# A change to a kernel

A Trainium2 kernel in Tile. Each change is traced through the code before it is run; then its result is given, and at the end why.

## The inputs

From the reference program:

~~~python
D_MODEL = 2048
BATCH = 1
SEQ = 256
DEPTH = 2
D_FOURIER = D_MODEL // 2
FOURIER_GROUPS = 8
FOURIER_GROUP_DIM = D_FOURIER // FOURIER_GROUPS
V_HEAD_DIM = 128
D_ATTN = D_MODEL // 2
N_HEADS = D_ATTN // V_HEAD_DIM
QK_NOPE_DIM = 128
QK_ROPE_DIM = 64
QK_HEAD_DIM = QK_NOPE_DIM + QK_ROPE_DIM
Q_LORA_RANK = D_MODEL // 4
KV_LORA_RANK = D_MODEL // 8
D_MIX = D_FOURIER + D_ATTN
IN_SPLITS = (D_FOURIER, D_FOURIER, Q_LORA_RANK, KV_LORA_RANK, QK_ROPE_DIM, D_ATTN)
D_IN = sum(IN_SPLITS)
ROPE_THETA = 10000.0
Q_BLOCK = 128
NORM_EPS = 1e-6
DEEPNORM_ALPHA = (2 * DEPTH) ** 0.25
DEEPNORM_BETA = (8 * DEPTH) ** -0.25
EPS = 1e-6
POOL_WINDOWS = (2, 4, 8, 16)
POOL_GROUPS = len(POOL_WINDOWS)
POOL_WIDTH = D_MODEL // 2
POOL_GC = POOL_WIDTH // POOL_GROUPS
DSA_HEADS = 16
DSA_HEAD_DIM = 64
DSA_WIDTH = DSA_HEADS * DSA_HEAD_DIM
IDX_HEADS = 16
IDX_DIM = 64
DSA_MAX_TOPK = 256
SWA_Q_HEADS = 32
SWA_KV_HEADS = 4
SWA_HEAD_DIM = 64
SWA_WIDTH = SWA_Q_HEADS * SWA_HEAD_DIM
def setup_inputs(seed=0):
    out = dict(first_inputs(seed))
    for name, value in second_inputs(seed + 1).items():
        if name != "x":
            out[name + "_2"] = value
    return out
def setup_inputs(seed=0):
    import zlib
    import numpy as np
    out = dict(_drawn_inputs(seed))
    spreads = {}
    factors = {'b_ada': 4.751,
     'q_norm': 8.0,
     'w_q_b': 3.031,
     'kv_norm': 8.0,
     'even_norm_2': 3.85,
     'even_pool_scale_2': 8.0,
     'even_q_gain_2': 8.0,
     'even_k_gain_2': 8.0,
     'odd_norm_2': 8.0,
     'odd_q_gain_2': 8.0,
     'odd_k_gain_2': 8.0,
     'odd_sinks_2': 34.63}
    for name, (base, spread) in spreads.items():
        noise = np.random.default_rng([zlib.crc32(name.encode()), seed]).standard_normal(out[name].shape)
        drawn = base * np.exp(spread * noise) if base else spread * noise
        out[name] = jnp.asarray(drawn.astype(out[name].dtype))
    for name, factor in factors.items():
        out[name] = (out[name] * factor).astype(out[name].dtype)
    return out
~~~

## The kernel

This version passes the check below. Parts that the changes do not touch are left out, as marked.

~~~python
import math
from contextlib import ExitStack
import numpy as np
import concourse.bass as bass
import concourse.tile as tile
from concourse import mybir
from concourse._compat import with_exitstack
F32 = mybir.dt.float32
F32R = mybir.dt.float32r
I32 = mybir.dt.int32
AF = mybir.ActivationFunctionType
ALU = mybir.AluOpType
# ... lines 13 to 16 left out
D = 2048
KC = 16
# ... lines 19 to 21 left out
ALPHA = 4.0 ** 0.25
TWO_PI = 2.0 * math.pi
C1 = 6.28125
# ... lines 25 to 44 stand in the diff
        return psd.tile([128, 512], F32, tag="d", name="pd")
    def PS():
        return pss.tile([128, 512], F32, tag="s", name="ps")
# ... lines 48 to 54 stand in the diff
        return ap.rearrange("p (a b) -> p a b", a=2)
    ident = const.tile([128, 128], F32, name="ident")
    nc.sync.dma_start(ident, a["k_ident"])
    ones = const.tile([128, 128], F32, name="ones")
    v.memset(ones, 1.0)
    x = [const.tile([128, D], F32, name=f"x{t}") for t in range(2)]
# ... lines 61 to 63 left out
    c_act = const.tile([128, KC], F32, name="c_act")
    c_raw = const.tile([128, KC], F32, name="c_raw")
# ... lines 66 to 73 left out
    for nm, r0, n in rows:
        sc.dma_start(prow[r0:r0 + n, :], a[nm].rearrange("l (k p) -> (l k) p", p=128))
    for i, nm in enumerate(("even_q_gain_2", "even_k_gain_2", "odd_q_gain_2", "odd_k_gain_2")):
        for h in range(2):
            sc.dma_start(prow[52 + i:53 + i, 64 * h:64 * h + 64], a[nm])
    cc2 = const.tile([128, 2, 128], F32, name="cc2")
# ... lines 80 to 83 left out
    pt = PT()
# ... lines 85 to 97 left out
    for j, off in ((0, 0.25), (1, 0.0)):
# ... lines 99 to 109 left out
    sc.activation(ct, c_raw, AF.Tanh, scale=0.5)
    v.scalar_tensor_tensor(ct, ct, 1.0, c_raw, op0=ALU.add, op1=ALU.mult)
    v.tensor_scalar(c_act, ct, 0.5, None, op0=ALU.mult)
    def split(hi, lo, src, scale=None):
        if scale is None:
            sc.activation(hi, src, AF.Copy)
            v.tensor_sub(lo, src, f(hi))
        else:
            sc.activation(hi, src, AF.Copy, scale=scale)
            v.scalar_tensor_tensor(lo, src, scale, f(hi), op0=ALU.mult, op1=ALU.subtract)
    def rsqrt(val, n, name="rs"):
# ... lines 121 to 130 left out
        r = small(n, name)
        v.tensor_scalar(r, u, -0.125, None, op0=ALU.mult)
        return r
    def mean_rstd(s, n, count):
        val = small(n, "mv")
# ... lines 136 to 152 stand in the diff
            return [(raw[:, :kb - ka, :n], wv[:, k0 + ka:k0 + kb, c0:c0 + n])]
        return src
    def natural(h, src, ks, n, pick=None, nn=None):
        ps = [PD() for _ in range(2)]
        nn = nn or n
        nk = len(ks)
        for kk, m, hi, lo in stream(src, nk, n):
            for t in range(2):
                for j in range(m):
                    hh, hlo = h(ks[kk + j])
                    wh, wl = hi[:, j, :n], lo[:, j, :n]
# ... lines 164 to 172 left out
    def transposed(h, src, ks, n):
        nb = n // 128
        ps = [PD() for _ in range(nb)]
        nk = len(ks)
        for kk, m, hi, lo in stream(src, nk, n):
            for c in range(nb):
                for j in range(m):
                    hh, hlo = h(ks[kk + j])
                    wh, wl = hi[:, j, c * 128:(c + 1) * 128], lo[:, j, c * 128:(c + 1) * 128]
                    st, en = kk + j == 0, kk + j == nk - 1
                    o = ps[c][:, :S]
                    pe.matmul(out=o, lhsT=wh, rhs=hh, start=st, stop=False)
                    pe.matmul(out=o, lhsT=wh, rhs=hlo, start=False, stop=False)
                    pe.matmul(out=o, lhsT=wl, rhs=hh, start=False, stop=en)
        return [p[:, :S] for p in ps]
    def mm3(o, l, r, first=True, last=True):
        pe.matmul(out=o, lhsT=l[0], rhs=r[0], start=first, stop=False)
        pe.matmul(out=o, lhsT=l[0], rhs=r[1], start=False, stop=False)
        pe.matmul(out=o, lhsT=l[1], rhs=r[0], start=False, stop=last)
    def gate2(dst, src):
# ... lines 193 to 216 stand in the diff
        val = small(1, "val")
        v.tensor_scalar(val, mv[:, 1:2], EPS, None, op0=ALU.add)
        return mv, rsqrt(val, 1)
    def bn_tile():
        return sm.tile([128, 4, 6], F32, tag="bn", name="bn", bufs=4)
    class Split:
# ... lines 223 to 226 left out
        def __call__(self, k):
            i, j = divmod(k, self.per)
            if i not in self.t:
# ... lines 230 to 259 stand in the diff
                v.bn_stats(out=st[:, cb, :], in_=x[t][:, cb * 512:(cb + 1) * 512])
# ... lines 261 to 302 stand in the diff
                    for t in range(2):
                        if first:
                            P[key, t] = B(name="p" + key)[:, :w]
                            sc.activation(P[key, t], ps[t], AF.Copy)
                        else:
                            v.tensor_add(P[key, t], ps[t], P[key, t])
                else:
                    for c in range(4):
                        i, j = divmod(key + c, 2)
                        if first and j == 0:
                            P["z", i] = B(name="z")
                        dst = P["z", i][:, j * 256:(j + 1) * 256]
                        if first:
# ... lines 316 to 321 stand in the diff
                    cqT, ckT, krT = mla_prep(l, P)
                if kind == "t":
# ... lines 324 to 361 stand in the diff
        qst = {}
        for t in range(2):
            qr = rope(ps[t].rearrange("p (h c) -> p h c", c=64), t, 8)
            for hh in range(2):
                stk = B(F32R, "qst").rearrange("p (h s c) -> p h s c", h=4, s=2)
                qv = qr[:, hh * 256:(hh + 1) * 256].rearrange("p (h c) -> p h c", c=64)
                sc.activation(stk[:, :, 0, :], qv, AF.Copy)
                v.tensor_sub(stk[:, :, 1, :], qv, f(stk[:, :, 0, :]))
                qst[t, hh] = stk
# ... lines 371 to 381 left out
        scale = 1.0 / math.sqrt(192.0)
        for hp in range(4):
# ... lines 384 to 404 left out
            po = PT()
            pos_ = []
            for j in range(2):
                hs = slice(j * 256, (j + 1) * 256)
                ps = PS()
                for t in range(2):
                    o = ps[:, t * 256:(t + 1) * 256]
                    tt = slice(j * 256 + t * 128, j * 256 + t * 128 + 128)
                    mm3(o, (qn[0][:, tt], qn[1][:, tt]), (kn[0][:, hs], kn[1][:, hs]), last=False)
                    pe.matmul(out=o, lhsT=qrT[hp][:, tt], rhs=krT[:, 0:256], start=False, stop=False)
                    pe.matmul(out=o, lhsT=qrT[hp][:, tt], rhs=krT[:, 256:512], start=False, stop=True)
                mx = small(2, "mx")
# ... lines 417 to 462 stand in the diff
            mv, rs = stats_ln(t, st[t])
            for cb in range(4):
                xs = x[t][:, cb * 512:(cb + 1) * 512]
                v.scalar_tensor_tensor(xs, xs, mv[:, 0:1], lng[cb], op0=ALU.subtract, op1=ALU.mult)
                v.scalar_tensor_tensor(xs, xs, rs, lnb[cb], op0=ALU.mult, op1=ALU.add)
    def rope(src, t, nh):
        q = B(name="rq")[:, :nh * 64]
        s = B(name="rs")[:, :nh * 64]
        q3 = q.rearrange("p (h c) -> p h c", c=32)
        s3 = s.rearrange("p (h c) -> p h c", c=64)
        cb = cosb[t][:, None, :]
# ... lines 474 to 479 left out
    def mla_prep(l, P):
# ... lines 481 to 485 left out
        rs = mean_rstd(ss, 4, 1.0)
# ... lines 487 to 497 left out
        for dst, key, n, col in ((cqT, "cq", 4, 32 + 4 * l), (ckT, "ckr", 2, 40 + 2 * l)):
            for j2 in range(0, n, 2):
# ... lines 500 to 503 left out
                for j in range(2):
                    hh, hl = dst(j2 + j)
                    split(hh, hl, pt[:, j * 256:(j + 1) * 256], scale=pcol[:, col + j2 + j:col + j2 + j + 1])
        krT = B(F32R, "krT")
        pt = PT()
# ... lines 509 to 513 left out
    def bias_tables():
        rb = B(name="rb")[0:32, 0:32]
        oh = [B(name="oh")[0:32, 0:384] for _ in range(2)]
# ... lines 517 to 519 left out
        pt = PT()
        pe.matmul(out=pt[0:32, 0:384], lhsT=rb, rhs=oh[0], start=True, stop=True)
        tab = [B(name="tab")[0:32, 0:384] for _ in range(2)]
        v.tensor_copy(tab[0], pt[0:32, 0:384])
        v.tensor_add(tab[1], tab[0], oh[1])
        d = [dram.tile([128, 16, 384], F32, name="bt0"), dram.tile([128, 32, 384], F32, name="bt1")]
        for i, n in ((0, 16), (1, 32)):
# ... lines 527 to 537 stand in the diff
        sc.activation(sq, src, AF.Square, scale=0.125)
        ss = small(nh, "hs")
        v.tensor_reduce(out=ss, in_=sq.rearrange("p (h c) -> p h c", c=64), axis=AX.X, op=ALU.add)
        rs = mean_rstd(ss, nh, 1.0)
        v.tensor_tensor(out=out, in0=src.rearrange("p (h c) -> p h c", c=64), in1=rs[:, :, None].to_broadcast([128, nh, 64]), op=ALU.mult)
    def pair_attention(qT, kT, vv, bias, sinks, po):
        mxs = small(4, "pmx")
        ls = []
        for e in range(2):
            r = slice(64 * e, 64 * e + 64)
            ps = PS()
            for t in (1, 0):
                o = ps[:, (1 - t) * 256:(1 - t) * 256 + 256]
# ... lines 551 to 557 stand in the diff
                                       op0=ALU.add, op1=ALU.max, accum_out=mxs[:, 2 * e + j:2 * e + j + 1])
            ls.append(lg)
        nm = small(4, "pnm")
        v.tensor_scalar(nm, mxs, -1.0, None, op0=ALU.mult)
        su = small(4, "psu")
        for e in range(2):
            for j, w in ((0, 256), (1, 128)):
                seg = slice(256 * j, 256 * j + w)
                i = 2 * e + j
                sc.activation(ls[e][:, seg], ls[e][:, seg], AF.Exp, bias=nm[:, i:i + 1], accum_out=su[:, i:i + 1])
        if sinks is not None:
            es = small(4, "es")
            v.tensor_tensor(out=v2(es), in0=v2(nm), in1=sinks[:, :, None].to_broadcast([128, 2, 2]), op=ALU.add)
            sc.activation(es, es, AF.Exp)
# ... lines 572 to 594 stand in the diff
            r = slice(64 * e, 64 * e + 64)
            v.scalar_tensor_tensor(tmp[r, :], po[r, e * 256:(e + 1) * 256], 0.5, g[r, :], op0=ALU.mult, op1=ALU.mult)
        split(y[0], y[1], tmp)
    def rms_rows(ss):
        s2 = small(2, "s2")
        v.tensor_reduce(out=s2, in_=ss, axis=AX.X, op=ALU.add)
        rs = mean_rstd(s2, 2, float(D))
        rr = const.tile([128, 2], F32, name="rr", tag="rr")
        v.tensor_copy(rr, rs)
        pt = PT()
# ... lines 605 to 611 left out
    def small_diag():
        return sm.tile([128, 128], F32, tag="dg", name="dg", bufs=2)
    def hT_from_x(hT, k4, col):
        for j2 in (0, 2):
# ... lines 616 to 620 left out
            for j in range(2):
                k = 4 * k4 + j2 + j
                hh, hl = hT(k)
# ... lines 624 to 628 left out
        ps = transposed(h, wsrc(w, 0, c0, 512), list(range(16)), 512)
# ... lines 630 to 635 left out
        pt = PT()
# ... lines 637 to 640 left out
    def out_proj(yT, w, ks, emit):
        for cb in range(4):
            def src(raw, ka, kb, cb=cb):
                wv = w.rearrange("(k p) n -> p k n", p=128)
                return [(raw[:, 0:kb - ka, :], wv[:, ks[ka]:ks[ka] + kb - ka, cb * 512:(cb + 1) * 512])]
            ps = natural(yT, src, ks, 512)
            emit(cb, ps)
    def even(ss):
        w = a["even_w_in_2"][0]
        hT = Split(16, 2, "hT")
        for k4 in range(4):
            hT_from_x(hT, k4, 0)
        rr, rb = rms_rows(ss)
        ks = list(range(16))
        wv = w.rearrange("(k p) n -> p k n", p=128)
# ... lines 656 to 658 left out
                dq[t, i] = B(name="dq")
        def src2(raw, ka, kb):
            return [(raw[:, 0:kb - ka, 0:280], wv[:, ka:kb, 2920:3200]), (raw[:, 0:kb - ka, 280:360], wv[:, ka:kb, 5248:5328])]
        ps = natural(hT, src2, ks, 360)
        kn, vv, iw = [], [[], []], []
        for t in range(2):
            r = rr[:, t:t + 1]
            sc.activation(dq[t, 1][:, 360:512], ps[t][:, 0:152], AF.Copy, scale=r)
            kk = B(name="dk")
            sc.activation(kk[:, 0:64], ps[t][:, 152:216], AF.Copy, scale=r)
            ik2 = ps[t][:, None, 280:344].to_broadcast([128, 2, 64])
            sc.activation(kk[:, 128:256].rearrange("p (z c) -> p z c", z=2), ik2, AF.Copy, scale=r)
            v2_ = ps[t][:, None, 216:280].to_broadcast([128, 2, 64])
            vt = B(F32R, "dv")
            vh, vl = vt[:, 0:128], vt[:, 128:256]
            sc.activation(vh.rearrange("p (z c) -> p z c", z=2), v2_, AF.Copy, scale=r)
            v.scalar_tensor_tensor(vl.rearrange("p (z c) -> p z c", z=2), v2_, r, f(vh).rearrange("p (z c) -> p z c", z=2), op0=ALU.mult, op1=ALU.subtract)
            vv[t] = (vh, vl)
            it = iw_t[t]
            v.tensor_scalar(it, ps[t][:, 344:360], r, 1.0 / 32.0, op0=ALU.mult, op1=ALU.mult)
            v.tensor_scalar(it, it, r, None, op0=ALU.mult)
            iw.append(it)
            head_norm(kk[:, 0:64], 1, kk[:, 64:128].rearrange("p (h c) -> p h c", c=64))
            v.tensor_copy(kk[:, 0:64], kk[:, 64:128])
            kn.append(kk)
        pt = qT_from(kn, 0)
        kTt = (B(F32R, "kTh"), B(F32R, "kTl"))
        split(kTt[0][:, 0:256], kTt[1][:, 0:256], pt[:, 0:256], scale=pcol[:, 53:54])
        split(kTt[0][:, 256:512], kTt[1][:, 256:512], pt[:, 256:512])
        kT = tuple(z[:, 0:256] for z in kTt)
        ikT = tuple(z[:, 256:512] for z in kTt)
        score = idx_t
        first = True
        for blk in range(2):
            ps = transposed(hT, wsrc(w, 0, 4224 + blk * 512, 512), ks, 512)
            for c in range(4):
                iq = (B(F32R, "iqh")[:, 0:256], B(F32R, "iql")[:, 0:256])
                split(iq[0], iq[1], ps[c])
                for e in range(2):
                    h = blk * 8 + c * 2 + e
                    r = slice(64 * e, 64 * e + 64)
                    p = PS()
                    for t in (1, 0):
                        mm3(p[:, (1 - t) * 256:(1 - t) * 256 + 256], tuple(z[r, t * 128:(t + 1) * 128] for z in iq), tuple(z[r, :] for z in ikT))
                    rl = B(name="relu")
                    sc.activation(rl[:, 0:384], p[:, 0:384], AF.Relu)
                    for t, seg in ((1, slice(0, 256)), (0, slice(256, 384))):
                        if first:
                            v.scalar_tensor_tensor(score[:, seg], rl[:, seg], iw[t][:, h:h + 1], cmask[:, seg], op0=ALU.mult, op1=ALU.add)
                        else:
                            v.scalar_tensor_tensor(score[:, seg], rl[:, seg], iw[t][:, h:h + 1], score[:, seg], op0=ALU.mult, op1=ALU.add)
                    first = False
        for seg in (slice(0, 256), slice(256, 384)):
# ... lines 712 to 718 left out
        for i, c0, n in ((0, 2048, 512), (1, 2560, 360)):
            ps = natural(hT, wsrc(w, 0, c0, n), ks, n)
            src = []
            for t in range(2):
                sc.activation(dq[t, i][:, 0:n], ps[t], AF.Copy, scale=rr[:, t:t + 1])
                head_norm(dq[t, i], 8, dq[t, i].rearrange("p (h c) -> p h c", c=64))
                src.append(dq[t, i])
            for j2 in (0, 2):
                pt = qT_from(src, j2)
                z = (B(F32R, "qTh"), B(F32R, "qTl"))
                split(z[0], z[1], pt, scale=qg8[:, 0:1])
                qT[i * 2 + j2 // 2] = z
        yT = Split(16, 2, "yT")
        G = {}
        gates_T(hT, w, 3200, rb, G, 4)
        gates_T(hT, w, 3712, rb, G, 6)
        for hq in range(4):
# ... lines 736 to 768 stand in the diff
            for t in range(2):
                z = (B(F32R, "pih"), B(F32R, "pil"))
                split(z[0], z[1], ps[t], scale=rr[:, t:t + 1])
                pin.append(z)
            gates_T(hT, w, 1024 + blk * 512, rb, G, 2 * blk)
            for gg in range(2):
                g = 2 * blk + gg
                pt = PT()
                for cc in range(2):
                    o = pt[:, cc * 256:(cc + 1) * 256]
                    cols = slice((2 * gg + cc) * 128, (2 * gg + cc + 1) * 128)
                    for t in range(2):
                        band = pm[2 * t + g // 2][:, (g % 2) * 256:(g % 2) * 256 + 256]
                        for i in range(2):
                            pe.matmul(out=o, lhsT=pin[t][i][:, cols], rhs=band, start=(t == 0 and i == 0), stop=(t == 1 and i == 1))
                pl = B(name="pool")
                v.tensor_tensor(out=v2(pl), in0=v2(pt), in1=rcb[g // 2][:, None, (g % 2) * 256:(g % 2) * 256 + 256].to_broadcast([128, 2, 256]), op=ALU.mult)
                plT = (B(F32R, "plh"), B(F32R, "pll"))
                split(plT[0], plT[1], pl)
# ... lines 788 to 794 stand in the diff
                for dd in range(2):
                    cs_ = slice(dd * 256, (dd + 1) * 256)
                    v.scalar_tensor_tensor(tmp[:, cs_], po[:, cs_], psc[:, 2 * g + dd:2 * g + dd + 1], G[g][:, cs_], op0=ALU.mult, op1=ALU.mult)
                split(yT.t[g][0], yT.t[g][1], tmp)
        ss2 = const.tile([128, 8], F32, name="ss_odd")
        hN = Split(16, 2, "hT")
        def emit(cb, ps):
            for t in range(2):
                xs = x[t][:, cb * 512:(cb + 1) * 512]
# ... lines 804 to 808 left out
    def odd(ss, hT):
# ... lines 810 to 812 left out
        ps = natural(hT, wsrc(w, 0, 2048, 512), ks, 512)
        vv = [[], []]
        kn = []
        for t in range(2):
            r = rr[:, t:t + 1]
            kk = B(name="sk")
# ... lines 819 to 825 left out
            vh, vl = B(F32R, "svh"), B(F32R, "svl")
# ... lines 827 to 832 left out
        for g2 in range(2):
# ... lines 834 to 840 left out
        for qc in range(4):
            ps = natural(hT, wsrc(w, 0, qc * 512, 512), ks, 512)
            src = []
# ... lines 844 to 856 left out
            for c in range(4):
                h0 = 8 * qc + 2 * c
                bt = load_bias(bt_d[1], h0, 2)
                po = PT()
                pair_attention(qT[c], kT[qc], [tuple(z[:, qc * 128:(qc + 1) * 128] for z in vv[t]) for t in range(2)],
                               lambda e: (bt[:, e, :], bt[:, e, 128:256]), sinkb[:, h0:h0 + 2], po)
                ch = 4 * qc + c
                gated(po, G[ch // 2][:, (ch % 2) * 256:(ch % 2) * 256 + 256], yT(ch))
        def emit(cb, ps):
            for t in range(2):
                z = B(name="res")
                v.tensor_add(z, ps[t], x[t][:, cb * 512:(cb + 1) * 512])
                nc.sync.dma_start(out[0, t * 128:(t + 1) * 128, cb * 512:(cb + 1) * 512], z)
        out_proj(yT, a["odd_w_out_2"][0], ks, emit)
# ... lines 871 to 880 stand in the diff
    iw_t = [const.tile([128, 16], F32, name=f"iw{t}") for t in range(2)]
    psc = const.tile([128, 8], F32, name="psc")
    v.tensor_scalar(psc, pcol[:, 44:52], 0.5, None, op0=ALU.mult)
    sc.dma_start(cmask, a["k_cmask"])
    sc.dma_start(sinkb, a["odd_sinks_2"].partition_broadcast(128))
    bt_d = bias_tables()
    ss = const.tile([128, 8], F32, name="ss_even")
    for t in range(2):
        for cb in range(4):
            sumsq(ss, t, cb)
# ... lines 891 to 895 left out
def _tables():
    s = np.arange(256)
    ang = 2.0 * np.pi * ((s[:, None] * s[None, :]) % 256) / 256.0
    cs = np.concatenate([np.cos(ang), np.sin(ang)], 1).astype(np.float32)
    c = np.arange(128)
    ang = 2.0 * np.pi * ((c[:, None] * c[None, :]) % 128) / 128.0
    sc = 1.0 / np.sqrt(256.0 * 128.0)
    cc = np.stack([np.cos(ang) * sc, -np.sin(ang) * sc], 1).astype(np.float32)
# ... lines 904 to 917 left out
    rcnt = np.zeros((1, 1024), np.float32)
# ... lines 919 to 946 left out
~~~

## The check

Each version is built for the chip and then run in the instruction-level simulator with its race detector on. The run must end, and the outputs must be finite and agree with the reference within bounds. A version can fail by a data race, a semaphore race, a deadlock, NaN or inf, wrong values, a read of memory that it has not written, or a refusal by the build. The simulator fills memory that was never written with NaN and refuses most reads of bytes that still belong to an earlier tile. Tile gives a tile its slot at its first write; tiles of one tag take their slots in the order in which the code first writes them, while other ready work may be reordered; a deadlock over slots is found when the kernel is built.

## Change 1, to the kernel above

~~~diff
--- before.py
+++ after.py
@@ -25,20 +25,34 @@
 C2 = float(np.float32(TWO_PI - C1))
 C3 = float(TWO_PI - C1 - C2)
 MAGIC = 12582912.0
+BUFS = 42
+BG_F, BG_R, BG_P, BG_O = (2, 2), (4, 4), (5, 5), (6, 4)
+UNITS = ([(0, 2), (2, 2), (4, 4), (8, 4), (12, 4)], [(0, 4), (4, 4), (8, 4), (12, 4)])
+GROUPS = ([(0, 2), (2, 6), (8, 8)], [(0, 4), (4, 6), (10, 6)])
 @with_exitstack
 def kernel_body(ctx: ExitStack, tc: tile.TileContext, a: dict, out: bass.AP, layers: int = 4):
     nc = tc.nc
     v, sc, pe = nc.vector, nc.scalar, nc.tensor
     const = ctx.enter_context(tc.tile_pool(name="const", bufs=1))
-    raw_p = ctx.enter_context(tc.tile_pool(name="raw", bufs=4))
-    hl_p = ctx.enter_context(tc.tile_pool(name="hl", bufs=4))
-    acc_p = ctx.enter_context(tc.tile_pool(name="acc", bufs=3))
-    b_p = ctx.enter_context(tc.tile_pool(name="b", bufs=54))
+    raw_p = ctx.enter_context(tc.tile_pool(name="raw", bufs=5))
+    ara_p = ctx.enter_context(tc.tile_pool(name="ara", bufs=3))
+    hl_p = ctx.enter_context(tc.tile_pool(name="hl", bufs=3))
+    acc_p = ctx.enter_context(tc.tile_pool(name="acc", bufs=4))
+    at_p = ctx.enter_context(tc.tile_pool(name="at", bufs=2))
     sm = ctx.enter_context(tc.tile_pool(name="sm", bufs=6))
     psd = ctx.enter_context(tc.tile_pool(name="psd", bufs=4, space=PSUM))
     pss = ctx.enter_context(tc.tile_pool(name="pss", bufs=2, space=PSUM))
     pst = ctx.enter_context(tc.tile_pool(name="pst", bufs=2, space=PSUM))
     dram = ctx.enter_context(tc.tile_pool(name="dram", bufs=1, space=DRAM))
+    b_p = ctx.enter_context(tc.tile_pool(name="b", bufs=BUFS))
+    def LG():
+        return at_p.tile([128, 512], F32, tag="lg", name="lg", bufs=4)
+    def PTT():
+        return (at_p.tile([128, 512], F32R, tag="ph", name="ph"), at_p.tile([128, 512], F32R, tag="pl", name="pl"))
+    def PTU():
+        return (at_p.tile([128, 256], F32R, tag="uh", name="uh"), at_p.tile([128, 256], F32R, tag="ul", name="ul"))
+    def RAW():
+        return raw_p.tile([128, 2, 512], F32, tag="raw", name="raw")
     def B(dt=F32, name="b"):
         return b_p.tile([128, 512], dt, tag="b", name=name)
     def PD():
@@ -48,7 +62,7 @@
     def PT():
         return pst.tile([128, 512], F32, tag="t", name="pt")
     def small(n, name="s", dt=F32):
-        return sm.tile([128, 32], dt, tag="s", name=name, bufs=24)[:, :n]
+        return sm.tile([128, 32], dt, tag="s", name=name, bufs=32)[:, :n]
     def f(ap):
         return ap.bitcast(F32)
     def v2(ap):
@@ -136,17 +150,15 @@
         v.tensor_scalar(val, s, 1.0 / count, EPS, op0=ALU.mult, op1=ALU.add)
         return rsqrt(val, n)
     def stream(src, nk, n):
-        for ka in range(0, nk, 4):
-            kb = min(nk, ka + 4)
-            raw = raw_p.tile([128, 4, 512], F32, tag="raw", name="raw")
-            for dst, ap in src(raw, ka, kb):
+        for kk in range(0, nk, 2):
+            m = min(2, nk - kk)
+            raw = RAW()
+            for dst, ap in src(raw, kk, kk + m):
                 nc.sync.dma_start(dst, ap)
-            for kk in range(ka, kb, 2):
-                m = min(2, kb - kk)
-                hi = hl_p.tile([128, 2, 512], F32R, tag="hi", name="whi")
-                lo = hl_p.tile([128, 2, 512], F32R, tag="lo", name="wlo")
-                split(hi[:, :m, :n], lo[:, :m, :n], raw[:, kk - ka:kk - ka + m, :n])
-                yield kk, m, hi, lo
+            hi = hl_p.tile([128, 2, 512], F32R, tag="hi", name="whi")
+            lo = hl_p.tile([128, 2, 512], F32R, tag="lo", name="wlo")
+            split(hi[:, :m, :n], lo[:, :m, :n], raw[:, :m, :n])
+            yield kk, m, hi, lo
     def wsrc(w, k0, c0, n):
         wv = w.rearrange("(k p) n -> p k n", p=128)
         def src(raw, ka, kb):
@@ -193,24 +205,53 @@
         th = B(name="th")[:, :src.free_size()] if False else B(name="th")
         sc.activation(th, src, AF.Tanh, scale=0.5)
         v.scalar_tensor_tensor(dst, th, 1.0, src, op0=ALU.add, op1=ALU.mult)
-    def ada_cols(l, c0, w):
+    def ada_acc(l, c0, w):
         accs = []
         wv = a["w_ada"][l].rearrange("(p r) n -> p r n", r=KC)
         for cc in c0:
             acc = acc_p.tile([128, 512], F32, tag="acc", name="acc")
             nc.gpsimd.memset(acc[:, :w], 0.0)
-            nc.gpsimd.dma_start(acc[0:1, :w], a["b_ada"][l:l + 1, cc:cc + w])
+            nc.sync.dma_start(acc[0:1, :w], a["b_ada"][l:l + 1, cc:cc + w])
             accs.append(acc[:, :w])
-        for r0 in range(0, KC, 4):
-            raws = []
-            for cc in c0:
-                raw = raw_p.tile([128, 4, 512], F32, tag="raw", name="araw")
-                nc.sync.dma_start(raw[:, :, :w], wv[:, r0:r0 + 4, cc:cc + w])
-                raws.append(raw)
-            for r in range(4):
-                for acc, raw in zip(accs, raws):
-                    v.scalar_tensor_tensor(acc, raw[:, r, :w], c_act[:, r0 + r:r0 + r + 1], acc, op0=ALU.mult, op1=ALU.add)
+        nr = 1024 // w
+        for r0 in range(0, KC, nr):
+            for acc, cc in zip(accs, c0):
+                raw = ara_p.tile([128, 1024], F32, tag="ara", name="ara").rearrange("p (r n) -> p r n", n=w)
+                nc.sync.dma_start(raw, wv[:, r0:r0 + nr, cc:cc + w])
+                for r in range(nr):
+                    v.scalar_tensor_tensor(acc, raw[:, r, :], c_act[:, r0 + r:r0 + r + 1], acc, op0=ALU.mult, op1=ALU.add)
+                yield
         return accs
+    md = {}
+    gb = {}
+    def ada_mod(l, k0, n):
+        accs = yield from ada_acc(l, (k0 * 128, D + k0 * 128), n * 128)
+        pm = PT()
+        for i in range(2):
+            for j in range(n):
+                pe.matmul(out=pm[:, i * n + j:i * n + j + 1], lhsT=accs[i][:, j * 128:(j + 1) * 128], rhs=ones[:, 0:1], start=True, stop=True)
+        if l not in md:
+            md[l] = sm.tile([128, 32], F32, tag="md", name="md", bufs=2)
+        v.tensor_copy(md[l][:, k0:k0 + n], pm[:, 0:n])
+        v.tensor_scalar(md[l][:, 16 + k0:16 + k0 + n], pm[:, n:2 * n], 1.0, None, op0=ALU.add)
+    def ada_gate(l, g):
+        accs = yield from ada_acc(l, (2 * D + g * 512,), 512)
+        ps = PT()
+        pe.matmul(out=ps, lhsT=ones, rhs=accs[0], start=True, stop=True)
+        z = B(name="gateb")
+        sc.activation(z, ps, AF.Copy)
+        gb[l, g] = z
+    bg = []
+    def step(n):
+        while n > 0 and bg:
+            try:
+                next(bg[0][1])
+                n -= 1
+            except StopIteration:
+                bg.pop(0)
+    def need(key):
+        while any(k == key for k, _ in bg):
+            step(1)
     def stats_ln(t, st):
         mv = small(2, "mv2")
         v.bn_aggr(out=mv, in_=st)
@@ -230,30 +271,29 @@
                 self.t[i] = (B(F32R, self.name + "h"), B(F32R, self.name + "l"))
             w = 512 // self.per
             return tuple(z[:, j * w:(j + 1) * w] for z in self.t[i])
-    if True:
-        craw = raw_p.tile([128, 4, 512], F32, tag="raw", name="csraw")
-        nc.sync.dma_start(craw[:, 0:2, :], a["k_cs"].rearrange("(t p) n -> p t n", p=128))
+    def fourier_cs():
+        craw = RAW()
+        nc.sync.dma_start(craw, a["k_cs"].rearrange("(t p) n -> p t n", p=128))
         cs = []
         for t in range(2):
             hi, lo = B(F32R, "cshi"), B(F32R, "cslo")
             split(hi, lo, craw[:, t, :])
             cs.append((hi, lo))
-    def fourier_weights(l):
-        wf = raw_p.tile([128, 4, 512], F32, tag="raw", name="wf")
-        nc.sync.dma_start(wf[:, 0:2, :].rearrange("p a (g d) -> p (a g) d", d=128), a["w_fmix"][l].rearrange("g c d -> c g d"))
-        m = {}
+        return cs
+    def fourier_weights(l, half):
+        wf = RAW()
+        nc.sync.dma_start(wf[:, 0, :].rearrange("p (g d) -> p g d", d=128), a["w_fmix"][l, 4 * half:4 * half + 4].rearrange("g c d -> c g d"))
+        m = []
         for i in range(2):
-            for half in range(2):
-                ps = PT()
-                pe.matmul(out=ps, lhsT=cc2[:, i, :], rhs=wf[:, half, :], start=True, stop=True)
-                hi, lo = B(F32R, "mh"), B(F32R, "ml")
-                split(hi, lo, ps)
-                m[i, half] = (hi, lo)
+            ps = PT()
+            pe.matmul(out=ps, lhsT=cc2[:, i, :], rhs=wf[:, 0, :], start=True, stop=True)
+            hi, lo = B(F32R, "mh"), B(F32R, "ml")
+            split(hi, lo, ps)
+            m.append((hi, lo))
         return m
-    st_next = [None, None]
-    def first_layer(l, groups):
+    def first_layer(l, groups, units):
         wi = a["w_in"][l]
-        xh = [[None] * 4 for _ in range(2)]
+        rsn = []
         for t in range(2):
             st = bn_tile()
             for cb in range(4):
@@ -261,42 +301,36 @@
             mv, rs = stats_ln(t, st)
             nm = small(1, "nm")
             v.scalar_tensor_tensor(nm, mv[:, 0:1], -1.0, rs, op0=ALU.mult, op1=ALU.mult)
-            for cb in range(4):
-                xh[t][cb] = B(name="xh")
-                sc.activation(xh[t][cb], x[t][:, cb * 512:(cb + 1) * 512], AF.Identity, bias=nm, scale=rs)
+            rsn.append((rs, nm))
         P = {}
         blocks = [("n", 2048, 512, "cq"), ("n", 2560, 320, "ckr"), ("n", 0, 512, "u0"), ("n", 512, 512, "u1"),
                   ("t", 1024, 512, 0), ("t", 1536, 512, 4), ("t", 2880, 512, 8), ("t", 3392, 512, 12)]
-        if l == 0:
-            mix = None
         for gi, (k0, n) in enumerate(groups):
             first, last = gi == 0, gi == len(groups) - 1
-            accs = ada_cols(l, (k0 * 128, D + k0 * 128), n * 128)
-            pm = PT()
-            for i in range(2):
-                for j in range(n):
-                    pe.matmul(out=pm[:, i * n + j:i * n + j + 1], lhsT=accs[i][:, j * 128:(j + 1) * 128], rhs=ones[:, 0:1], start=True, stop=True)
-            md = small(2 * n, "md")
-            v.tensor_copy(md[:, 0:n], pm[:, 0:n])
-            v.tensor_scalar(md[:, n:2 * n], pm[:, n:2 * n], 1.0, None, op0=ALU.add)
+            for u0, un in units:
+                if u0 < k0 + n:
+                    need((l, u0))
             hT = Split(n, 2, "hT")
             for j2 in range(0, n, 2):
                 pt = PT()
+                for t in range(2):
+                    xh = B(name="xh")[:, 0:256]
+                    sc.activation(xh, x[t][:, (k0 + j2) * 128:(k0 + j2 + 2) * 128], AF.Identity, bias=rsn[t][1], scale=rsn[t][0])
+                    for j in range(2):
+                        pe.transpose(pt[:, j * 256 + t * 128:j * 256 + t * 128 + 128], xh[:, j * 128:(j + 1) * 128], ident)
+                full = B(name="hfull")
                 for j in range(2):
                     k = k0 + j2 + j
-                    for t in range(2):
-                        pe.transpose(pt[:, j * 256 + t * 128:j * 256 + t * 128 + 128], xh[t][k // 4][:, (k % 4) * 128:(k % 4) * 128 + 128], ident)
-                full = B(name="hfull")
-                for j in range(2):
-                    jj = j2 + j
-                    hh, hl = hT(jj)
+                    hT(j2 + j)
                     cs_ = slice(j * 256, j * 256 + 256)
-                    v.tensor_scalar(full[:, cs_], pt[:, cs_], md[:, n + jj:n + jj + 1], md[:, jj:jj + 1], op0=ALU.mult, op1=ALU.add)
+                    sc.activation(full[:, cs_], pt[:, cs_], AF.Identity, scale=md[l][:, 16 + k:17 + k], bias=md[l][:, k:k + 1])
                 hi2, lo2 = hT.t[j2 // 2]
                 split(hi2, lo2, full)
-            if gi == 1 or len(groups) == 1:
-                mix = fourier_weights(l)
-            for kind, c0, w, key in blocks:
+            nbg = 0
+            for u0, un in units:
+                if k0 + n <= u0 and (last or u0 < k0 + n + groups[gi + 1][1]):
+                    nbg += 2 * un * 16 // 8
+            for bi, (kind, c0, w, key) in enumerate(blocks):
                 fn = natural if kind == "n" else transposed
                 ps = fn(hT, wsrc(wi, k0, c0, w), list(range(n)), w)
                 if kind == "n":
@@ -316,6 +350,7 @@
                             sc.activation(dst, ps[c], AF.Copy)
                         else:
                             v.tensor_add(dst, ps[c], dst)
+                step((bi + 1) * nbg // 8 - bi * nbg // 8)
                 if not last:
                     continue
                 if key == "ckr":
@@ -324,38 +359,39 @@
                     for i in range(key // 2, key // 2 + 2):
                         gate2(P["z", i], P["z", i])
         gz = P
-        u = {}
-        for t in range(2):
-            for i in range(2):
-                u[t, i] = (B(F32R, "uh"), B(F32R, "ul"))
-                split(u[t, i][0], u[t, i][1], P[f"u{i}", t])
         yT = Split(16, 2, "yT")
         def emit_y(g2, po):
             tmp = B(name="ytmp")
             v.scalar_tensor_tensor(tmp, po, 0.5, gz["z", g2], op0=ALU.mult, op1=ALU.mult)
             yT(2 * g2)
             split(yT.t[g2][0], yT.t[g2][1], tmp)
-        for g2 in range(4):
-            ab = []
-            for j in range(2):
-                g = 2 * g2 + j
-                ps = PS()
-                off = (g % 4) * 128
-                for t in range(2):
-                    lu = tuple(z[:, off:off + 128] for z in u[t, g // 4])
-                    mm3(ps, lu, cs[t], first=t == 0, last=t == 1)
-                hi, lo = B(F32R, "abh"), B(F32R, "abl")
-                split(hi, lo, ps)
-                ab.append((hi, lo))
-            po = PT()
-            for j in range(2):
-                g = 2 * g2 + j
-                off = (g % 4) * 128
-                for i in range(2):
-                    lw = tuple(z[:, off:off + 128] for z in mix[i, g // 4])
-                    mm3(po[:, j * 256:(j + 1) * 256], lw, tuple(z[:, i * 256:(i + 1) * 256] for z in ab[j]), first=i == 0, last=i == 1)
-            emit_y(g2, po)
+        cs = fourier_cs()
+        for half in range(2):
+            mix = fourier_weights(l, half)
+            u = []
+            for t in range(2):
+                u.append((B(F32R, "uh"), B(F32R, "ul")))
+                split(u[t][0], u[t][1], P[f"u{half}", t])
+            for gg in range(2):
+                ab = []
+                for j in range(2):
+                    ps = PS()
+                    off = (2 * gg + j) * 128
+                    for t in range(2):
+                        mm3(ps, tuple(z[:, off:off + 128] for z in u[t]), cs[t], first=t == 0, last=t == 1)
+                    hi, lo = B(F32R, "abh"), B(F32R, "abl")
+                    split(hi, lo, ps)
+                    ab.append((hi, lo))
+                po = PT()
+                for j in range(2):
+                    off = (2 * gg + j) * 128
+                    for i in range(2):
+                        mm3(po[:, j * 256:(j + 1) * 256], tuple(z[:, off:off + 128] for z in mix[i]),
+                            tuple(z[:, i * 256:(i + 1) * 256] for z in ab[j]), first=i == 0, last=i == 1)
+                emit_y(2 * half + gg, po)
+                step(BG_F[l])
         wq = a["w_q_b"][l].rearrange("(k p) (h c) -> p k h c", p=128, c=192)
+        step(BG_R[l])
         def src_rope(raw, ka, kb):
             return [(raw[:, k - ka, :].rearrange("p (h c) -> p h c", c=64), wq[:, k, :, 128:192]) for k in range(ka, kb)]
         ps = natural(cqT, src_rope, list(range(4)), 512)
@@ -417,46 +453,41 @@
                 v.tensor_reduce(out=mx, in_=v2(ps), axis=AX.X, op=ALU.max, negate=True)
                 nb = small(2, "nb")
                 v.tensor_scalar(nb, mx, scale, None, op0=ALU.mult)
-                pr = B(name="prob")
+                pr = LG()
                 su = small(2, "su")
                 for t in range(2):
                     sc.activation(pr[:, t * 256:(t + 1) * 256], ps[:, t * 256:(t + 1) * 256], AF.Exp, bias=nb[:, t:t + 1], scale=scale, accum_out=su[:, t:t + 1])
                 rc = small(2, "rc")
                 v.reciprocal(rc, su)
                 for t in range(2):
-                    v.tensor_scalar(pr[:, t * 256:(t + 1) * 256], pr[:, t * 256:(t + 1) * 256], rc[:, t:t + 1], None, op0=ALU.mult)
+                    sc.activation(pr[:, t * 256:(t + 1) * 256], pr[:, t * 256:(t + 1) * 256], AF.Copy, scale=rc[:, t:t + 1])
                 pt = PT()
                 for kt in range(2):
                     for t in range(2):
                         pe.transpose(pt[:, kt * 256 + t * 128:kt * 256 + t * 128 + 128], pr[:, t * 256 + kt * 128:t * 256 + kt * 128 + 128], ident)
-                pT = (B(F32R, "pTh"), B(F32R, "pTl"))
+                pT = PTT()
                 split(pT[0], pT[1], pt)
                 pos_.append(pT)
                 for kt in range(2):
                     vs = tuple(z[:, kt * 256 + j * 128:kt * 256 + j * 128 + 128] for z in vn)
                     mm3(po[:, hs], vs, tuple(z[:, kt * 256:(kt + 1) * 256] for z in pT), first=kt == 0, last=kt == 1)
             emit_y(4 + hp, po)
-        gb = []
-        for g in range(0, 4, 2):
-            for acc in ada_cols(l, (2 * D + g * 512, 2 * D + (g + 1) * 512), 512):
-                ps = PT()
-                pe.matmul(out=ps, lhsT=ones, rhs=acc, start=True, stop=True)
-                z = B(name="gateb")
-                sc.activation(z, ps, AF.Copy)
-                gb.append(z)
+            step(BG_P[l])
         lng, lnb = [], []
         for cb in range(4):
             for lst, nm in ((lng, "ln_g"), (lnb, "ln_b")):
                 z = B(name="lnp")
-                sc.dma_start(z, a[nm][l:l + 1, cb * 512:(cb + 1) * 512].partition_broadcast(128))
+                nc.sync.dma_start(z, a[nm][l:l + 1, cb * 512:(cb + 1) * 512].partition_broadcast(128))
                 lst.append(z)
         st = [bn_tile() for _ in range(2)]
         for cb in range(4):
+            need((l, "g", cb))
             ps = natural(yT, wsrc(a["w_out"][l], 0, cb * 512, 512), list(range(16)), 512)
+            step(BG_O[l])
             for t in range(2):
                 xs = x[t][:, cb * 512:(cb + 1) * 512]
                 tmp = B(name="otmp")
-                v.tensor_mul(tmp, ps[t], gb[cb])
+                v.tensor_mul(tmp, ps[t], gb[l, cb])
                 v.scalar_tensor_tensor(xs, xs, ALPHA, tmp, op0=ALU.mult, op1=ALU.add)
                 v.bn_stats(out=st[t][:, cb, :], in_=xs)
         for t in range(2):
@@ -527,11 +558,11 @@
             sc.dma_start(d[i].rearrange("r h n -> h r n"), tab[i][0:n, None, :].to_broadcast([n, 128, 384]))
         return d
     def load_bias(d, h0, n):
-        t = B(name="bias").rearrange("p (h j) -> p h j", h=n)
+        t = at_p.tile([128, 512], F32, tag="bias", name="bias", bufs=3).rearrange("p (h j) -> p h j", h=n)
         nh = d.shape[1]
         base = d[0:1, h0:h0 + 1, 127:128]
         src = bass.AP(tensor=base.tensor, offset=base.offset, ap=[[nh * 384 - 1, 128], [384, n], [1, 256]])
-        sc.dma_start(t, src)
+        nc.sync.dma_start(t, src)
         return t
     def head_norm(src, nh, out):
         sq = B(name="sq")[:, :nh * 64]
@@ -551,7 +582,7 @@
                 q = tuple(z[r, t * 128:(t + 1) * 128] for z in qT)
                 mm3(o, q, tuple(z[r, :] for z in kT))
             b1, b0 = bias(e)
-            lg = B(name="lg")
+            lg = LG()
             for j, w, bb in ((0, 256, b1), (1, 128, b0)):
                 seg = slice(256 * j, 256 * j + w)
                 v.tensor_tensor_reduce(out=lg[:, seg], in0=ps[:, seg], in1=bb, scale=1.0, scalar=TAKEN if sinks is None else sinks[:, e:e + 1],
@@ -572,23 +603,23 @@
             v.tensor_add(su, su, es)
         rc = small(4, "prc")
         v.reciprocal(rc, su)
-        pT = []
         for e in range(2):
             for j, w in ((0, 256), (1, 128)):
                 seg = slice(256 * j, 256 * j + w)
                 i = 2 * e + j
-                v.tensor_scalar(ls[e][:, seg], ls[e][:, seg], rc[:, i:i + 1], None, op0=ALU.mult)
-            pt = PT()
-            for dst, s0 in ((0, 256), (128, 0), (256, 128)):
-                pe.transpose(pt[:, dst:dst + 128], ls[e][:, s0:s0 + 128], ident)
-            hi, lo = B(F32R, "ph"), B(F32R, "pl")
-            split(hi[:, 0:384], lo[:, 0:384], pt[:, 0:384])
-            pT.append((hi, lo))
+                sc.activation(ls[e][:, seg], ls[e][:, seg], AF.Copy, scale=rc[:, i:i + 1])
+        t0, t1 = PTT(), PTU()
+        pt = PT()
         for e in range(2):
-            o = po[:, e * 256:(e + 1) * 256]
-            mm3(o, vv[0], tuple(z[:, 0:256] for z in pT[e]), last=False)
-            for l_, r_ in ((0, 0), (0, 1), (1, 0)):
-                pe.matmul(out=o[:, 128:256], lhsT=vv[1][l_], rhs=pT[e][r_][:, 256:384], start=False, stop=(l_ == 1))
+            for dst, s0 in ((0, 256), (128, 0)):
+                pe.transpose(pt[:, e * 256 + dst:e * 256 + dst + 128], ls[e][:, s0:s0 + 128], ident)
+        split(t0[0], t0[1], pt)
+        pt = PT()
+        for e in range(2):
+            pe.transpose(pt[:, e * 128:(e + 1) * 128], ls[e][:, 128:256], ident)
+        split(t1[0], t1[1], pt[:, 0:256])
+        mm3(po, vv[0], t0, last=False)
+        mm3(v2(po)[:, :, 128:256], vv[1], tuple(v2(z) for z in t1), first=False)
     def gated(po, g, y):
         tmp = B(name="gtmp")[:, :256]
         for e in range(2):
@@ -736,33 +767,35 @@
             for j in range(2):
                 c = 2 * hq + j
                 bt = load_bias(bt_d[0], 2 * c, 2)
-                b0 = B(name="bias0")[:, 0:256].rearrange("p (h j) -> p h j", h=2)
+                b0 = at_p.tile([128, 256], F32, tag="bias0", name="bias0").rearrange("p (h j) -> p h j", h=2)
                 v.tensor_tensor(out=b0, in0=bt[:, :, 128:256], in1=score[:, None, 256:384].to_broadcast([128, 2, 128]), op=ALU.add)
                 v.tensor_tensor(out=bt, in0=bt, in1=score[:, None, 0:256].to_broadcast([128, 2, 256]), op=ALU.add)
                 po = PT()
                 pair_attention(tuple(z[:, j * 256:(j + 1) * 256] for z in qT[hq]), kT, vv,
                                lambda e: (bt[:, e, :], b0[:, e, :]), None, po)
                 gated(po, G[4 + hq][:, j * 256:(j + 1) * 256], yT(8 + c))
-        praw = raw_p.tile([128, 4, 512], F32, tag="raw", name="praw")
-        nc.sync.dma_start(praw.rearrange("p a b -> p (a b)").rearrange("p (t g n) -> p t g n", t=2, g=4), a["k_pool"].rearrange("(t p) g n -> p t g n", p=128))
         pm = []
-        for i in range(4):
-            z = B(F32R, "pm")
-            sc.activation(z, praw[:, i, :], AF.Copy)
-            pm.append(z)
+        for t in range(2):
+            praw = RAW()
+            nc.sync.dma_start(praw.rearrange("p a (g n) -> p (a g) n", g=2), a["k_pool"][t * 128:(t + 1) * 128])
+            for i in range(2):
+                z = B(F32R, "pm")
+                sc.activation(z, praw[:, i, :], AF.Copy)
+                pm.append(z)
         rcb = []
         for i in range(2):
             z = B(name="rcnt")
-            sc.dma_start(z, a["k_rcnt"][:, i * 512:(i + 1) * 512].partition_broadcast(128))
+            nc.sync.dma_start(z, a["k_rcnt"][:, i * 512:(i + 1) * 512].partition_broadcast(128))
             rcb.append(z)
-        pwr = raw_p.tile([128, 4, 512], F32, tag="raw", name="pwr")
-        nc.sync.dma_start(pwr.rearrange("p a (c d) -> p (a c) d", c=2), a["even_pool_w_2"][0].rearrange("g (c p) d -> p (g c) d", p=128))
         pw = []
         for i in range(2):
-            hi = hl_p.tile([128, 2, 512], F32R, tag="hi", name="pwh")
-            lo = hl_p.tile([128, 2, 512], F32R, tag="lo", name="pwl")
-            split(hi, lo, pwr[:, 2 * i:2 * i + 2, :])
-            pw.append((hi, lo))
+            pwr = RAW()
+            nc.sync.dma_start(pwr.rearrange("p a (c d) -> p (a c) d", c=2), a["even_pool_w_2"][0, 2 * i:2 * i + 2].rearrange("g (c p) d -> p (g c) d", p=128))
+            pw.append([])
+            for g in range(2):
+                z = (B(F32R, "pwh"), B(F32R, "pwl"))
+                split(z[0], z[1], pwr[:, g, :])
+                pw[i].append(z)
         for blk in range(2):
             ps = natural(hT, wsrc(w, 0, blk * 512, 512), ks, 512)
             pin = []
@@ -788,7 +821,7 @@
                 po = PT()
                 for dd in range(2):
                     for cc in range(2):
-                        wt = tuple(z[:, g % 2, cc * 256 + dd * 128:cc * 256 + dd * 128 + 128] for z in pw[g // 2])
+                        wt = tuple(z[:, cc * 256 + dd * 128:cc * 256 + dd * 128 + 128] for z in pw[g // 2][g % 2])
                         mm3(po[:, dd * 256:(dd + 1) * 256], wt, tuple(z[:, cc * 256:(cc + 1) * 256] for z in plT), first=cc == 0, last=cc == 1)
                 yT(2 * g)
                 tmp = B(name="ptmp")
@@ -871,10 +904,13 @@
     def finish():
         for t in range(2):
             nc.sync.dma_start(out[0, t * 128:(t + 1) * 128, :], x[t])
-    first_layer(0, [(0, 2), (2, 2), (4, 4), (8, 4), (12, 4)])
+    for l in range(2):
+        bg.extend(((l, k0), ada_mod(l, k0, n)) for k0, n in UNITS[l])
+        bg.extend(((l, "g", g), ada_gate(l, g)) for g in range(4))
+    first_layer(0, GROUPS[0], UNITS[0])
     if layers == 1:
         return finish()
-    first_layer(1, [(0, 4), (4, 4), (8, 4), (12, 4)])
+    first_layer(1, GROUPS[1], UNITS[1])
     if layers == 2:
         return finish()
     idx_t = const.tile([128, 384], F32, name="score")
~~~

### Trace

1. The diff, in order.
- Constants and pools: `b` goes from 54 to 42 slots; raw tiles are halved (5 slots); new pools `ara` and `at`; `hl` 3, `acc` 4; `small` 32.
- `stream`: one raw tile per two k-chunks.
- `ada_cols` becomes the generators `ada_acc`, `ada_mod` and `ada_gate`, driven by `step` and `need`; new tag `md`; gate tiles in tag `b`.
- `fourier_cs` and `fourier_weights(l, half)` are built late, the latter per half.
- `first_layer`: `xh` per chunk pair, modulation on the scalar engine, late `u`.
- MLA: `LG` and `PTT` replace `b` tiles.
- Output loop: `need` and `step`; `load_bias` moves to `at` and the sync queue.
- `pair_attention`: both heads share one 512-column product.
- `even`: `pm` and `pw` load in halves, and `pw` moves from `hl` to eight `b` tiles.
- Tail: `bg` is filled and the groups change.

2. Space, in KiB per partition. Before: b 108, raw 32, hl 32, acc 6, total 178. After: b 84, raw 20, ara 12, hl 24, acc 8, at 28 (lg 8, ph/pl 8, uh/ul 4, bias 6, bias0 2), total 176. `sm` gains eight 128-byte tiles and two `md` tiles, 1.25 KiB. The net is 0.75 KiB less than the passing code, with the printed const tiles unchanged, so space closes.

3. Do the generators cover each read of `md`? With n=2, w=256 and nr=4, the trips are 4 × 2 accumulators = 8 yields; with n=4 there are 16. Group (2,6) has k0+n=8, so `if u0 < k0 + n` needs units 0, 2 and 4, which fill columns 0 to 7. Group (4,6) of layer 1 needs units 0, 4 and 8, columns 0 to 11. The last groups need 12. `need` runs until the key is popped, which follows the `v.tensor_copy` into `md[l]`. Closed.

4. Is `gb[l, cb]` written before `tmp = ps[t] * gb`? `need((l, "g", cb))` stands before the product, and `gb[l, g] = z` precedes the pop. Closed.

5. Does the merged attention product keep its columns? `t0` holds at e*256+0 the transpose of `ls[e][:, 256:384]` (queries 0-127) and at +128 that of columns 0:128 (queries 128-255, keys 0-127). `t1` holds queries 128-255, keys 128-255. `mm3(po, vv[0], t0, last=False)` starts over all 512 columns of one bank; `mm3(v2(po)[:, :, 128:256], vv[1], ..., first=False)` adds to columns 128:256 of each half. By the Trainium skill's page "PSUM — Partial Sum Buffer", a matmul without `first_mm` accumulates where the bit is set, and the first product set all 512 columns. The values agree.

6. Tag `b` in `first_layer`. Layer 0, last group: P holds 8 natural tiles and 8 `z`, hT has 4 pairs = 8, and `mla_prep` gives 4+2+1 = 7, so 31 plus temporaries. Fourier, second trip of half 0: `z` 7, cqT/ckT/krT 7, u1 2, cs 4, mix 4, u 4, ab 4, yT 2 = 34, plus `ytmp` and a new pair = 37. By the step counts one gate tile at most is live there until the end of that phase: 38. The printed part of MLA at hp=3 gives z 1, latent 7, yT 14, qrT 1, gates 4, qn/kn/vn 6 = 33, plus 3 = 36. The output loop is yT 16, gates 4, lnp 8, otmp 1 = 29. The printed counts fit 42.

7. Tag `b` in `even`. Up to the DSA loop: hT `Split(16, 2)` is 8 pairs = 16 tiles, dv 2, kT 2, qT 8, G[4..7] 4 if they lie in `b`; one yT pair and `gtmp` make 35. This fits.

8. The pool branch of `even`. When it is entered, hT's 16 tiles are live: `natural(hT, wsrc(w, 0, blk * 512, 512), ks, 512)` with all 16 chunks runs again at blk=1. `yT(8 + c)` for c = 0 to 7 made pairs 4 to 7, 8 tiles, which `out_proj` reads later. That is 24. Then, in code order: `pm` 4 (28), `rcb` 2 (30), `pw` 2 × 2 × (`pwh`, `pwl`) = 8 (38). At blk=0, `pih`/`pil` for two t give 4 (42). Every slot is taken.

9. The next first write in the tag: does anything release a slot before it? `gates_T(hT, w, 1024 + blk * 512, rb, G, 2 * blk)` follows; its tile lines are left out. Without them, the next printed one is `pl = B(name="pool")` at gg=0, tile 43.
- `pin` is read with `cols` 0:256 at gg=0 and 256:512 at gg=1, so it outlives gg=0.
- `pm[0]` and `pm[2]` are read at gg=0 and gg=1; `pm[1]`, `pm[3]`, `rcb[1]` and `pw[1]` wait for blk=1; `rcb[0]` is read by the very instruction that writes `pl`; `pw[0]` is read by the product that needs `plT`, after `pl`.
- hT waits for blk=1 and yT for `out_proj`.
None is free.

10. Could reordering free one? The gg=1 pool matmuls write a `PT` tile. In tag `t` the order is pt(gg=0), po(gg=0), pt(gg=1), and po(gg=0) needs `plT`, which needs `pl`. So gg=1 cannot run ahead and `pin` stays. Could blk=1 run ahead and free hT? The blk=1 `natural` can at best fill PSUM, but its evacuation writes new `pih` tiles, later in tag `b` than `pl`; `gates_T` of blk=1 then needs four `PD` tiles while two of the four are held. hT stays held.

11. What in the old code kept this open? `pw` lay in `hl` (2 pairs of 4 slots) and `b` had 54: 30 + 4 + pl 1 + plT 2 + ptmp 1 + a yT pair 2 = 40, plus gates, fits. The change adds 8 tiles and removes 12 slots.

12. Weighing: values, generator order, attention and space close. The slot cycle in step 9 holds on every schedule: `pl` waits for a slot, and every holder waits directly or through `PT` order for `pl`. Unseen `b` tiles could only worsen the count. The forecast is a slot deadlock, found when the kernel is built.

Verdict before the run: it deadlocks (chance of passing: 5 in 100).

### Result

The version deadlocked.

~~~text
DeadlockException: Deadlock detected!
Tile bias_13765 (needed by I-13766, InstDMACopy from kernel.py::565) is waiting for a slot of tag 'bias' (without tag= or offset=, a tile's tag is its name) of pool 'at' (bufs=3); all of that tag's slots are held by bias_13557, bias_13627, bias_13695.
Tile gate_11574 (needed by I-11575, InstTensorTensor from kernel.py::664) is waiting for a slot of tag 'b' of pool 'b' (bufs=42); all of that tag's slots are held by hTh_8572, hTh_8583, hTh_8594, hTh_8605, hTh_8616, hTh_8627, hTh_8638, hTh_8649, hTl_8573, hTl_8584, hTl_8595, hTl_8606, hTl_8617, hTl_8628, hTl_8639, hTl_8650, pih_11322, pih_11326, pil_11323, pil_11327, pm_11142, pm_11144, pm_11148, pm_11150, pwh_11158, pwh_11162, pwh_11168, pwh_11172, pwl_11159, pwl_11163, pwl_11169, pwl_11173, rcnt_11152, rcnt_11154, yTh_10658, yTh_10794, yTh_10930, yTh_11066, yTl_10659, yTl_10795, yTl_10931, y [cut]
Tile pd_11656 (needed by I-11664, InstMatmult from kernel.py::181) is waiting for a slot of tag 'd' of pool 'psd' (bufs=4); all of that tag's slots are held by pd_11330, pd_11331, pd_11332, pd_11333.
Tile whi_11714 (needed by I-11716, InstActivation from kernel.py::129) is waiting for a slot of tag 'hi' of pool 'hl' (bufs=3); all of that tag's slots are held by whi_11660, whi_11678, whi_11696.
Tile raw_11814 (needed by I-11815, InstDMACopy from kernel.py::157) is waiting for a slot of tag 'raw' (without tag= or offset=, a tile's tag is its name) of pool 'raw' (bufs=5); all of that tag's slots are held by raw_11712, raw_11730, raw_11748, raw_11766, raw_11784.
If the tiles on a line above must be live at the same time, raise bufs= for their tag or give some of them another tag.
  line 979, in kernel: with tile.TileContext(nc) as tc:
~~~

## Trying a fix

Steps 8 and 9 found it: `gate_11574` is the 43rd tile after the 42 counted for tag `b`; its line is cut inside the last `yTl`. Each `blk` uses one half of `pm`, `rcb` and `pw`, so the repair loads only that half inside the loop.

~~~diff
--- before.py
+++ after.py
@@ -775,27 +775,21 @@
                                lambda e: (bt[:, e, :], b0[:, e, :]), None, po)
                 gated(po, G[4 + hq][:, j * 256:(j + 1) * 256], yT(8 + c))
-        pm = []
-        for t in range(2):
+        for blk in range(2):
+            pm = []
             praw = RAW()
-            nc.sync.dma_start(praw.rearrange("p a (g n) -> p (a g) n", g=2), a["k_pool"][t * 128:(t + 1) * 128])
-            for i in range(2):
+            for t in range(2):
+                nc.sync.dma_start(praw[:, t, :].rearrange("p (g n) -> p g n", g=2), a["k_pool"][t * 128:(t + 1) * 128, 2 * blk:2 * blk + 2, :])
                 z = B(F32R, "pm")
-                sc.activation(z, praw[:, i, :], AF.Copy)
+                sc.activation(z, praw[:, t, :], AF.Copy)
                 pm.append(z)
-        rcb = []
-        for i in range(2):
-            z = B(name="rcnt")
-            nc.sync.dma_start(z, a["k_rcnt"][:, i * 512:(i + 1) * 512].partition_broadcast(128))
-            rcb.append(z)
-        pw = []
-        for i in range(2):
+            rcb = B(name="rcnt")
+            nc.sync.dma_start(rcb, a["k_rcnt"][:, blk * 512:(blk + 1) * 512].partition_broadcast(128))
+            pw = []
             pwr = RAW()
-            nc.sync.dma_start(pwr.rearrange("p a (c d) -> p (a c) d", c=2), a["even_pool_w_2"][0, 2 * i:2 * i + 2].rearrange("g (c p) d -> p (g c) d", p=128))
-            pw.append([])
+            nc.sync.dma_start(pwr.rearrange("p a (c d) -> p (a c) d", c=2), a["even_pool_w_2"][0, 2 * blk:2 * blk + 2].rearrange("g (c p) d -> p (g c) d", p=128))
             for g in range(2):
                 z = (B(F32R, "pwh"), B(F32R, "pwl"))
                 split(z[0], z[1], pwr[:, g, :])
-                pw[i].append(z)
-        for blk in range(2):
+                pw.append(z)
             ps = natural(hT, wsrc(w, 0, blk * 512, 512), ks, 512)
             pin = []
@@ -812,9 +806,9 @@
                     cols = slice((2 * gg + cc) * 128, (2 * gg + cc + 1) * 128)
                     for t in range(2):
-                        band = pm[2 * t + g // 2][:, (g % 2) * 256:(g % 2) * 256 + 256]
+                        band = pm[t][:, (g % 2) * 256:(g % 2) * 256 + 256]
                         for i in range(2):
                             pe.matmul(out=o, lhsT=pin[t][i][:, cols], rhs=band, start=(t == 0 and i == 0), stop=(t == 1 and i == 1))
                 pl = B(name="pool")
-                v.tensor_tensor(out=v2(pl), in0=v2(pt), in1=rcb[g // 2][:, None, (g % 2) * 256:(g % 2) * 256 + 256].to_broadcast([128, 2, 256]), op=ALU.mult)
+                v.tensor_tensor(out=v2(pl), in0=v2(pt), in1=rcb[:, None, (g % 2) * 256:(g % 2) * 256 + 256].to_broadcast([128, 2, 256]), op=ALU.mult)
                 plT = (B(F32R, "plh"), B(F32R, "pll"))
                 split(plT[0], plT[1], pl)
@@ -822,5 +816,5 @@
                 for dd in range(2):
                     for cc in range(2):
-                        wt = tuple(z[:, cc * 256 + dd * 128:cc * 256 + dd * 128 + 128] for z in pw[g // 2][g % 2])
+                        wt = tuple(z[:, cc * 256 + dd * 128:cc * 256 + dd * 128 + 128] for z in pw[g % 2])
                         mm3(po[:, dd * 256:(dd + 1) * 256], wt, tuple(z[:, cc * 256:(cc + 1) * 256] for z in plT), first=cc == 0, last=cc == 1)
                 yT(2 * g)
~~~

At blk=0, hT 16, yT 8, `pm` 2, `rcb` 1, `pw` 4 and `pin` 4 make 35; likely two gates, then `pl` and `plT`, give 40. At blk=1 the count before the gates is 39, and hT is released by their products. No pool grows. The remaining risk is a later slot shortage in `odd`, partly left out: likely at most 42 there. A pass is more likely than not. Chance of passing: 77 in 100.

The patched version passed the check.

The pass confirms that the slot cycle is gone and that nothing behind it in `odd` fails the check; the patched version was not run on a chip. The patch cures the fault and keeps `BUFS = 42`. It gives up loading the second half of `pm`, `rcb` and `pw` ahead of the first block. No run tested one of the three alone. Keeping `pw` in `hl`, which now has 3 slots per tag, is another place to mend. The forecast's gate count was a guess at left-out lines.

## Why change 1 failed

The deciding rule for the order comes from the check's text: slots of one tag are filled in the order in which the code first writes its tiles; the message names the holders, and a slot is held until its tile's last use is done. Here every holder's last reader depends on the waiting write, directly or through slots that come free only after it.

Before the change, `pw` in `hl` and the larger tag `b` left room for the gates and the pool tiles.

On a chip. The build stops while the instructions are being ordered, so no program exists and nothing reaches a chip.

The trace in hindsight. Step 8 decided it: its 24, 38 and 42 recount exactly, and step 9's release check holds.

Step 12, "`pl` waits for a slot", names the wrong tile: the one that waits is a gate, written earlier, inside `gates_T`. Step 9 had marked those lines as left out and fell back on `pl`, the next printed tile; the `pl` argument of step 10 starts from that. Step 12's "directly or through `PT` order" also leaves out a link: the readers of hT at blk=1 wait for accumulators of `psd`, as the line for `pd_11656` shows.

Step 10, "two of the four are held", is false for the stop that occurred: the message names four, `pd_11330` to `pd_11333`, likely the products of `gates_T` at blk=0, so blk=1 likely got no accumulator at all.

Step 7's gates in `b` were a guess; the message confirms that a gate tile uses tag `b`.

To carry over. When a change cuts a tag's slots or moves long-lived tiles into a tag, count the tiles live at the point of greatest demand, including those that helpers called there write. Then ask whether any holder's last reader can run without the next first write, since ready work may be reordered ahead of it.
